# Starting the first expert's weight loads and high-part copies during the routing phase

A Trainium2 kernel in raw Bass, reviewed for correctness before it was run.

## The reference

~~~python
import jax, jax.numpy as jnp
from jax import lax
import numpy as np
D_MODEL = 1024
BATCH = 1
SEQ = 256
DEPTH = 1
DEC_BATCH = 1
DEC_SEQ = 1024
PAST_LEN = 128
GRID_W = 64
GLA_HEADS = 4
GLA_DK = 128
GLA_DV = 256
GLA_RANK = 16
GLA_GATE_NORM = 16.0
GLA_CHUNK = 64
GLA_QK = GLA_HEADS * GLA_DK
GLA_V = GLA_HEADS * GLA_DV
ATT_HEADS = 8
ATT_KV_HEADS = 2
ATT_HD = 128
ATT_Q = ATT_HEADS * ATT_HD
ATT_KV = ATT_KV_HEADS * ATT_HD
ROPE_THETA = 10000.0
Q_BLOCK = 128
N_EXPERTS = 16
CAPACITY_FACTOR = 2
EXPERT_FF = 2048
EPS = 1e-6
IN_SPLITS = (GLA_QK, GLA_QK, GLA_V, GLA_V, GLA_RANK, GLA_RANK, ATT_Q, ATT_KV, ATT_KV, D_MODEL, D_MODEL)
D_IN = GLA_QK * 2 + GLA_V * 2 + GLA_RANK * 2 + ATT_Q + ATT_KV * 2 + D_MODEL * 2
kernel_name = 'hybrid_gla_gqa_ec_encoder'
def _split_points():
    pts, acc = [], 0
    for w in IN_SPLITS[:-1]:
        acc += w
        pts.append(acc)
    return pts
def _rmsnorm(x, g):
    xf = x.astype(jnp.float32)
    y = xf * lax.rsqrt(jnp.mean(xf * xf, axis=-1, keepdims=True) + EPS) * g.astype(jnp.float32)
    return y.astype(x.dtype)
def _gla_one_direction(q, k, v, lg):
    B, H, S, dk = q.shape
    dv = v.shape[-1]
    C = GLA_CHUNK
    N = S // C
    q = q.reshape(B, H, N, C, dk)
    k = k.reshape(B, H, N, C, dk)
    v = v.reshape(B, H, N, C, dv)
    b = jnp.cumsum(lg.reshape(B, H, N, C, dk), axis=3)
    bT = b[:, :, :, -1:, :]
    q_t = q * jnp.exp(b)
    k_t = k * jnp.exp(-b)
    k_hat = k * jnp.exp(bT - b)
    mask = jnp.tril(jnp.ones((C, C), dtype=bool))
    A = jnp.where(mask, jnp.einsum('bhnid,bhnjd->bhnij', q_t, k_t), 0.0)
    o_intra = jnp.einsum('bhnij,bhnjv->bhniv', A, v)
    U = jnp.einsum('bhncd,bhncv->bhndv', k_hat, v)
    decay = jnp.exp(bT[:, :, :, 0, :])
    def step(state, inp):
        q_n, U_n, d_n = inp
        o_n = jnp.einsum('bhcd,bhdv->bhcv', q_n, state)
        return d_n[..., None] * state + U_n, o_n
    s0 = jnp.zeros((B, H, dk, dv), jnp.float32)
    _, o_inter = lax.scan(step, s0, (jnp.moveaxis(q_t, 2, 0), jnp.moveaxis(U, 2, 0), jnp.moveaxis(decay, 2, 0)))
    o = o_intra + jnp.moveaxis(o_inter, 0, 2)
    return o.reshape(B, H, S, dv)
def _gla_branch(q, k, v, g, r_f, r_b, w_gk_f, b_gk_f, w_gk_b, b_gk_b, gla_norm):
    B, S, _ = q.shape
    def heads(t, d):
        return t.reshape(B, S, GLA_HEADS, d).transpose(0, 2, 1, 3).astype(jnp.float32)
    qh = heads(q, GLA_DK) * (GLA_DK ** -0.5)
    kh = heads(k, GLA_DK)
    vh = heads(v, GLA_DV)
    lg_f = heads(jax.nn.log_sigmoid((r_f @ w_gk_f + b_gk_f).astype(jnp.float32)) / GLA_GATE_NORM, GLA_DK)
    lg_b = heads(jax.nn.log_sigmoid((r_b @ w_gk_b + b_gk_b).astype(jnp.float32)) / GLA_GATE_NORM, GLA_DK)
    o_f = _gla_one_direction(qh, kh, vh, lg_f)
    o_b = jnp.flip(_gla_one_direction(jnp.flip(qh, 2), jnp.flip(kh, 2), jnp.flip(vh, 2), jnp.flip(lg_b, 2)), 2)
    o = _rmsnorm(o_f + o_b, gla_norm)
    o = o.transpose(0, 2, 1, 3).reshape(B, S, GLA_V)
    return (o * jax.nn.silu(g.astype(jnp.float32))).astype(q.dtype)
def _axial_rope_tables(S):
    rows = S // GRID_W
    pos_r = jnp.repeat(jnp.arange(rows), GRID_W).astype(jnp.float32)
    pos_c = jnp.tile(jnp.arange(GRID_W), rows).astype(jnp.float32)
    half = ATT_HD // 2
    inv = ROPE_THETA ** (-jnp.arange(0, half, 2, dtype=jnp.float32) / half)
    ang = jnp.concatenate([pos_r[:, None] * inv, pos_c[:, None] * inv], axis=-1)
    return jnp.cos(ang), jnp.sin(ang)
def _apply_rope(x, cos, sin):
    xf = x.astype(jnp.float32).reshape(x.shape[:-1] + (ATT_HD // 2, 2))
    x0, x1 = xf[..., 0], xf[..., 1]
    out = jnp.stack([x0 * cos - x1 * sin, x0 * sin + x1 * cos], axis=-1)
    return out.reshape(x.shape)
def _gqa_branch(q, k, v, q_norm, k_norm):
    B, S, _ = q.shape
    G = ATT_HEADS // ATT_KV_HEADS
    qh = q.reshape(B, S, ATT_HEADS, ATT_HD).transpose(0, 2, 1, 3)
    kh = k.reshape(B, S, ATT_KV_HEADS, ATT_HD).transpose(0, 2, 1, 3)
    vh = v.reshape(B, S, ATT_KV_HEADS, ATT_HD).transpose(0, 2, 1, 3).astype(jnp.float32)
    cos, sin = _axial_rope_tables(S)
    qh = _apply_rope(_rmsnorm(qh, q_norm), cos, sin) * (ATT_HD ** -0.5)
    kh = _apply_rope(_rmsnorm(kh, k_norm), cos, sin)
    nb = S // Q_BLOCK
    qb = qh.reshape(B, ATT_KV_HEADS, G, nb, Q_BLOCK, ATT_HD).transpose(3, 0, 1, 2, 4, 5)
    def block(q_blk):
        s = jnp.einsum('bhgqd,bhkd->bhgqk', q_blk, kh)
        p = jax.nn.softmax(s, axis=-1)
        return jnp.einsum('bhgqk,bhkd->bhgqd', p, vh)
    o = lax.map(block, qb)
    o = o.transpose(1, 3, 4, 2, 0, 5)
    return o.reshape(B, S, ATT_Q).astype(q.dtype)
def _expert_choice_ffn(h, w_router, w_e_gate, w_e_up, w_e_down):
    B, S, D = h.shape
    T = B * S
    cap = CAPACITY_FACTOR * T // N_EXPERTS
    ht = h.reshape(T, D)
    aff = jax.nn.softmax((ht @ w_router).astype(jnp.float32), axis=-1)
    gate_vals, idx = lax.top_k(aff.T, cap)
    xe = ht[idx]
    hid = jax.nn.silu(jnp.einsum('ecd,edf->ecf', xe, w_e_gate)) * jnp.einsum('ecd,edf->ecf', xe, w_e_up)
    ye = jnp.einsum('ecf,efd->ecd', hid, w_e_down) * gate_vals[..., None].astype(h.dtype)
    out = jnp.zeros((T, D), ye.dtype).at[idx.reshape(-1)].add(ye.reshape(-1, D))
    return out.reshape(B, S, D).astype(h.dtype)
def _layer(x, norm_mix, w_in, w_gk_f, b_gk_f, w_gk_b, b_gk_b, gla_norm, q_norm, k_norm,
           w_o_gla, w_o_att, w_out, norm_ffn, w_router, w_e_gate, w_e_up, w_e_down):
    h = _rmsnorm(x, norm_mix)
    proj = h @ w_in
    gq, gk, gv, gg, r_f, r_b, aq, ak, av, z_a, z_b = jnp.split(proj, _split_points(), axis=-1)
    o_a = _gla_branch(gq, gk, gv, gg, r_f, r_b, w_gk_f, b_gk_f, w_gk_b, b_gk_b, gla_norm)
    o_b = _gqa_branch(aq, ak, av, q_norm, k_norm)
    merged = jax.nn.sigmoid(z_a) * (o_a @ w_o_gla) + jax.nn.sigmoid(z_b) * (o_b @ w_o_att)
    x = x + merged @ w_out
    x = x + _expert_choice_ffn(_rmsnorm(x, norm_ffn), w_router, w_e_gate, w_e_up, w_e_down)
    return x
def _trunk(x, params):
    for l in range(DEPTH):
        x = _layer(x, *[p[l] for p in params])
    return x
def setup_inputs(seed: int = 0) -> dict:
    key = jax.random.key(seed)
    ks = jax.random.split(key, 24)
    L = DEPTH
    def nrm(k, shape, scale):
        return jax.random.normal(k, shape, jnp.float32) * scale
    return {
        'x_prompt': nrm(ks[0], (BATCH, SEQ, D_MODEL), 1.0),
        'x_sample': nrm(ks[1], (DEC_BATCH, DEC_SEQ, D_MODEL), 1.0),
        'norm_mix': 1.0 + nrm(ks[2], (L, D_MODEL), 0.02),
        'w_in': nrm(ks[3], (L, D_MODEL, D_IN), D_MODEL ** -0.5),
        'w_gk_f': nrm(ks[4], (L, GLA_RANK, GLA_QK), GLA_RANK ** -0.5),
        'b_gk_f': nrm(ks[5], (L, GLA_QK), 0.1),
        'w_gk_b': nrm(ks[6], (L, GLA_RANK, GLA_QK), GLA_RANK ** -0.5),
        'b_gk_b': nrm(ks[7], (L, GLA_QK), 0.1),
        'gla_norm': 1.0 + nrm(ks[8], (L, GLA_DV), 0.02),
        'q_norm': 1.0 + nrm(ks[9], (L, ATT_HD), 0.02),
        'k_norm': 1.0 + nrm(ks[10], (L, ATT_HD), 0.02),
        'w_o_gla': nrm(ks[11], (L, GLA_V, D_MODEL), GLA_V ** -0.5),
        'w_o_att': nrm(ks[12], (L, ATT_Q, D_MODEL), ATT_Q ** -0.5),
        'w_out': nrm(ks[13], (L, D_MODEL, D_MODEL), D_MODEL ** -0.5),
        'norm_ffn': 1.0 + nrm(ks[14], (L, D_MODEL), 0.02),
        'w_router': nrm(ks[15], (L, D_MODEL, N_EXPERTS), D_MODEL ** -0.5),
        'w_e_gate': nrm(ks[16], (L, N_EXPERTS, D_MODEL, EXPERT_FF), D_MODEL ** -0.5),
        'w_e_up': nrm(ks[17], (L, N_EXPERTS, D_MODEL, EXPERT_FF), D_MODEL ** -0.5),
        'w_e_down': nrm(ks[18], (L, N_EXPERTS, EXPERT_FF, D_MODEL), EXPERT_FF ** -0.5),
    }
def reference(x_prompt, x_sample, norm_mix, w_in, w_gk_f, b_gk_f, w_gk_b, b_gk_b, gla_norm, q_norm, k_norm,
              w_o_gla, w_o_att, w_out, norm_ffn, w_router, w_e_gate, w_e_up, w_e_down):
    params = (norm_mix, w_in, w_gk_f, b_gk_f, w_gk_b, b_gk_b, gla_norm, q_norm, k_norm,
              w_o_gla, w_o_att, w_out, norm_ffn, w_router, w_e_gate, w_e_up, w_e_down)
    y_prompt = _trunk(x_prompt, params)
    y_sample = _trunk(x_sample, params)
    return (y_prompt, y_sample)
_drawn_inputs = setup_inputs
def setup_inputs(seed=0):
    import zlib
    import numpy as np
    out = dict(_drawn_inputs(seed))
    spreads = {}
    factors = {'norm_mix': 3.031,
     'b_gk_f': 3.864,
     'b_gk_b': 3.975,
     'gla_norm': 5.108,
     'q_norm': 8.0,
     'k_norm': 8.0,
     'norm_ffn': 3.506}
    for name, (base, spread) in spreads.items():
        noise = np.random.default_rng([zlib.crc32(name.encode()), seed]).standard_normal(out[name].shape)
        drawn = base * np.exp(spread * noise) if base else spread * noise
        out[name] = __import__('jax').numpy.asarray(drawn.astype(out[name].dtype))
    for name, factor in factors.items():
        out[name] = (out[name] * factor).astype(out[name].dtype)
    return out
~~~

## The kernel before

This version passed the check below.

Parts that the change does not touch are left out, as marked.

~~~python
from contextlib import ExitStack
import numpy as np
import concourse.bass as bass
from concourse import mybir
ALU = mybir.AluOpType
ACT = mybir.ActivationFunctionType
AX = mybir.AxisListType
F32 = mybir.dt.float32
F32R = mybir.dt.float32r
BF16 = mybir.dt.bfloat16
U32 = mybir.dt.uint32
U8 = mybir.dt.uint8
P = 128
D = 1024
TS, TP = 1024, 256
T = TS + TP
NT, NTS = T // P, TS // P
KC = D // P
GRID_W = 64
GH, DK, DV, RANK, CH = 4, 128, 256, 16, 64
NCH, NCHS = T // CH, TS // CH
GATE_NORM = 16.0
AH, KVH, HD = 8, 2, 128
GR = AH // KVH
HEADS = AH + KVH
NE, FF = 16, 2048
CS, CP = 2 * TS // NE, 2 * TP // NE
CT = CS + CP
EPS = 1e-6
UW = 512
MU = UW // P
NB, NA = 7, 6
G_Q, G_KV, G_V, G_G = 0, 2, 3, 5
C_Q, C_K, C_ZA, C_ZB = 0, 512, 1024, 2048
TOK3 = [(0, 512), (512, 1024), (1024, T)]
CR = 8
ST = 16
class Phase:
    def __init__(self, nc, ctx, tag):
        self.nc, self.ctx, self.tag, self.counted, self.stores = nc, ctx, tag, [], []
        self.passed = self.ctx.enter_context(nc.semaphore(f"{tag}_passed"))
    def sb(self, name, shape, dt=F32):
        return self.ctx.enter_context(self.nc.sbuf_tensor(f"{self.tag}_{name}", shape, dt))
    def ps(self, name, shape):
        return self.ctx.enter_context(self.nc.psum_tensor(f"{self.tag}_{name}", shape, F32))
    def landed(self, name, n=1):
        s = [self.nc.alloc_semaphore(f"{self.tag}_{name}{i}") for i in range(n)]
        return s if n > 1 else s[0]
    def stored(self, name, n):
        s = [self.ctx.enter_context(self.nc.semaphore(f"{self.tag}_{name}{i}")) for i in range(n)]
        self.stores += s
        return s
    def done(self, *names):
        s = [self.ctx.enter_context(self.nc.semaphore(f"{self.tag}_{n}")) for n in names]
# ... lines 55 to 86 left out
def project(nc, x, w_cols, norm_mix, qk_norms, cos, sin, cst, act_hl, proj_t, proj_c, rT, ss):
    with ExitStack() as ctx:
# ... lines 89 to 105 left out
        HH = HEADS // 2
# ... lines 107 to 111 left out
        WIDTHS = [HD >> i for i in range(1, HD.bit_length())]
        HSTEPS = 10 + len(WIDTHS)
# ... lines 114 to 129 left out
        with nc.Block() as block:
# ... lines 131 to 201 left out
            def _(act):
# ... lines 203 to 222 left out
                def hi(s, landed):
                    act.wait_ge(w_in[s], landed)
                    act.activation(whi[:, s], raw[:, s], ACT.Copy).then_inc(w_hi, 1)
                def evac(q, s, use, src, width):
                    act.wait_ge(p_full, CR + q + 1)
                    act.wait_ge(stored[s], ST + 16 * use)
                    act.activation(stage[:, s, 0:width], src, ACT.Copy).then_inc(p_out, 1)
                def evac_tok(n):
                    for t in range(NT):
# ... lines 232 to 241 left out
                act.wait_ge(r_in, 16)
                act.activation(rhi[:], rraw[:], ACT.Copy).then_inc(r_hi, 1)
                hi(1, 16)
                with act.Fori(0, NB // 2) as i:
# ... lines 246 to 259 left out
                for d in range(2):
                    act.wait_ge(p_full, CR + tok_n + chan_n + 1)
                    act.activation(rT[d][:], ps_c[0:RANK, d].rearrange("p c n -> p (c n)")[:, 0:T], ACT.Copy).then_inc(p_out, 1)
            @block.vector
            def _(dve):
# ... lines 265 to 278 left out
                def lo(s, n):
                    dve.wait_ge(w_hi, CR + n + 1)
                    dve.tensor_tensor(wlo[:, s], raw[:, s], whi[:, s].bitcast(F32), ALU.subtract).then_inc(w_lo, 1)
                norm(0, 0)
                tiles(dve, tile_lo, lambda: lo(0, 0))
# ... lines 284 to 329 left out
def keys(nc, proj_t, ss, inv, cst, kT, vv):
    with ExitStack() as ctx:
        ph = Phase(nc, ctx, "ky")
        W = KVH * HD
# ... lines 334 to 340 left out
        with nc.Block() as block:
# ... lines 342 to 348 left out
            def _(act):
# ... lines 350 to 352 left out
                act.wait_ge(kv_in[1], 16)
                act.activation(vv[:, 0], kv[:, :, W:2 * W], ACT.Copy).then_inc(v_hi, 1)
                act.wait_ge(turned, CR + 1)
                act.activation(kT[:, 0], ps[:], ACT.Copy).then_inc(k_hi, 1)
            @block.vector
            def _(dve):
# ... lines 359 to 368 left out
                dve.wait_ge(k_hi, CR + 1)
                dve.tensor_tensor(kT[:, 1], ps[:], kT[:, 0].bitcast(F32), ALU.subtract).then_inc(k_lo, 1)
            @block.tensor
            def _(pe):
# ... lines 373 to 379 left out
def attention(nc, proj_t, inv, cst, kT, vv, act_hl):
    with ExitStack() as ctx:
# ... lines 382 to 393 left out
        QT = (5, 7)
# ... lines 395 to 422 left out
        with nc.Block() as block:
# ... lines 424 to 439 left out
            def _(act):
                def q_high(n, g):
                    act.wait_ge(q_tp, CR + 2 * n + g + 1)
                    act.activation(qT[:, 0, GR * g:GR * g + GR], ps_q[:], ACT.Copy).then_inc(q_hi, 1)
                def exp(n, h, L):
                    H, s = 8 * n + h, h % 2
                    act.wait_ge(s_max, CR + H + 1)
                    act.wait_ge(p_tp, CR + 2 * H - 2)
                    act.activation(prob[:, s, 0:L], ps_s[:, s, 0:L], ACT.Exp, bias=nmax[:, s:s + 1],
                                   accum_out=rsum[:, s:s + 1]).then_inc(s_exp, 1)
                def high(n, h, L):
                    H, hb = 8 * n + h, L // P // 2
                    for j in range(2):
                        act.wait_ge(p_tp, CR + 2 * H + j + 1)
                        act.wait_ge(o_full, CR + 4 * n + h // 2 - 1)
                        act.activation(pT[:, 0, h // 2 % 2, hb * j:hb * j + hb, h % 2], ps_p[:, j, 0:hb], ACT.Copy).then_inc(p_hi, 1)
                def out_high(n, u, L):
                    dst, src = out_slots(n, u)
                    act.wait_ge(o_full, CR + 4 * n + u + 1)
                    act.activation(dst[0], src, ACT.Copy).then_inc(o_hi, 1)
                def body(n, L, more):
                    for h in range(AH):
# ... lines 462 to 475 left out
            def _(dve):
# ... lines 477 to 480 left out
                def row_max(n, h, L):
                    H, s = 8 * n + h, h % 2
                    dve.wait_ge(s_full, CR + H + 1)
                    dve.wait_ge(s_exp, CR + H - 1)
                    dve.tensor_reduce(nmax[:, s:s + 1], ps_s[:, s, 0:L], AX.X, ALU.max, negate=True).then_inc(s_max, 1)
                def scale(n, h, L):
                    H, s = 8 * n + h, h % 2
# ... lines 488 to 491 left out
                def low(n, h, L):
                    H, hb = 8 * n + h, L // P // 2
                    for j in range(2):
                        dve.wait_ge(p_hi, CR + 2 * H + j + 1)
                        dst = slice(hb * j, hb * j + hb)
                        to = [pT[:, i, h // 2 % 2, dst, h % 2] for i in range(2)]
                        dve.tensor_tensor(to[1], ps_p[:, j, 0:hb], to[0].bitcast(F32), ALU.subtract).then_inc(p_lo, 1)
                def out_low(n, u, L):
                    dst, src = out_slots(n, u)
# ... lines 501 to 522 left out
            def _(pe):
# ... lines 524 to 529 left out
                def scores(n, h, L):
                    H = 8 * n + h
# ... lines 532 to 575 left out
def mix(nc, tag, act_hl, w, z_rows, out, add=None):
    with ExitStack() as ctx:
        ph = Phase(nc, ctx, tag)
        WC = 2 * P
# ... lines 580 to 588 left out
        NU, PU = D // WC, WC // P
# ... lines 590 to 593 left out
        with nc.Block() as block:
# ... lines 595 to 603 left out
            def _(pool):
                for u, s in units:
                    pool.wait_ge(w_lo, CR + u - 1)
                    pool.dma_start(raw[:, s], w_d[:, :, u * WC:(u + 1) * WC]).then_inc(w_in[s], 16)
                    for t in range(u * PU, (u + 1) * PU):
                        pool.wait_ge(gated, CR + t - 1)
# ... lines 610 to 614 left out
            def _(act):
                def high(u, s):
                    act.wait_ge(w_in[s], 16 * (u // 2) + 16)
                    if u >= 2:
                        act.wait_ge(full, CR + (u - 1) * PU * 3)
                    act.activation(whl[0][:, s], raw[:, s], ACT.Copy).then_inc(w_hi, 1)
                high(0, 0)
                for t, s, u, m in tiles:
# ... lines 623 to 628 left out
            def _(dve):
                def low(u, s):
                    dve.wait_ge(w_hi, CR + u + 1)
                    dve.tensor_tensor(whl[1][:, s], raw[:, s], whl[0][:, s].bitcast(F32), ALU.subtract).then_inc(w_lo, 1)
                low(0, 0)
                for t, s, u, m in tiles:
# ... lines 635 to 638 left out
                    dve.wait_ge(stored[s], ST + 16 * (t // 2))
                    dve.tensor_tensor(o[:, s], ps[:, s, 0:3].rearrange("p c n -> p (c n)")[:, 0:T], sig[:, s], ALU.mult).then_inc(gated, 1)
                    if add is not None:
                        dve.wait_ge(gated, CR + t + 1)
# ... lines 643 to 653 left out
def gla(nc, proj_t, proj_c, wg, bg, g_norm, masks, rT, cst, act_hl):
    with ExitStack() as ctx:
# ... lines 656 to 666 left out
        S = ph.sb("states", [P, 2, NCH - 1, DV])
        A = ph.sb("A", [P, 2, 2, P])
# ... lines 669 to 684 left out
        NU = NCH - 2
# ... lines 686 to 697 left out
        with nc.Block() as block:
            @block.sync
            def _(sp):
# ... lines 701 to 703 left out
                with sp.Fori(0, GH) as i:
# ... lines 705 to 710 left out
                    for d in range(2):
                        sp.dma_start(wgate[:, d], wg[d][:, bass.ds(i * DK, DK)]).then_inc(w_in, 16)
                        sp.dma_start(bias[:, d:d + 1], bg[d].rearrange("o (p u) -> (o p) u", u=1)[bass.ds(i * DK, DK)]).then_inc(w_in, 16)
                    sp.wait_ge(o_full, CR + NT * i)
                    sp.wait_ge(o_ready, CR + NT * i)
# ... lines 716 to 743 left out
            def _(act):
                def gates_in(i, d):
                    act.wait_ge(w_in, 64 * i + 64)
                    act.wait_ge(e_done, CR + 3 * (2 * i + d))
                    act.wait_ge(gates, CR + 2 * i + d + 1)
# ... lines 749 to 767 left out
                def k_hat_out(i, d):
                    act.wait_ge(kh_tp, CR + 2 * i + d + 1)
                    act.activation(khT[:], kh_ps, ACT.Copy).then_inc(kh_out, 1)
                def body(i, last):
                    soft_ln(i, 0)
# ... lines 773 to 780 left out
                    act.activation(g[:], g[:], ACT.Silu).then_inc(silu_done, 1)
                    def high(t):
                        act.wait_ge(o_tp, CR + NT * i + t + 1)
                        act.activation(act_hl[:, 0, bass.ds(2 * i, 2), t * P:(t + 1) * P], t_ps, ACT.Copy).then_inc(o_hi, 1)
                    for t in range(NT):
                        n, s = NT * i + t, t % 2
# ... lines 787 to 889 left out
            def _(pe):
                def gate_logits(i, d):
                    pe.wait_ge(w_in, 64 * i + 64)
                    pe.wait_ge(z_done, CR + 2 * i + d)
                    for c, (a, w) in enumerate(TOK3):
# ... lines 895 to 954 left out
def finish_mixer(nc, x, merged, w_out, norm_ffn, w_router, cst, y, h2, affT):
    with ExitStack() as ctx:
        ph = Phase(nc, ctx, "fm")
        WC = 256
        NU = D // WC
# ... lines 960 to 990 left out
        with nc.Block() as block:
            @block.sync
            def _(sp):
                ph.start(sp)
                for u in range(NU):
                    sp.dma_start(raw[:, u], w_d[:, :, u * WC:(u + 1) * WC]).then_inc(w_in[u], 16)
                def body(n, s, i):
                    sp.wait_ge(x1_done, CR + n + 1)
# ... lines 999 to 1016 left out
            def _(act):
                def high(n, s, i):
                    act.wait_ge(m_in[s], 16 * i + 16)
                    act.wait_ge(x_full, CR + n - 1)
                    act.activation(mhl[0][:, s], mg[:, s], ACT.Copy).then_inc(m_hi, 1)
                def aff_out(n):
                    act.wait_ge(a_tp, CR + n + 1)
                    act.activation(affT[:, bass.ds(n * P, P)], ps_a[0:NE, 0:P], ACT.Copy).then_inc(a_out, 1)
                def body(n, s, i):
                    if not last(n, 2):
# ... lines 1027 to 1034 left out
                    act.wait_ge(r_full, CR + n)
                    act.activation(hT[:], ps_h[:], ACT.Copy).then_inc(h_out, 1)
                    if not first(n):
                        aff_out(n - 1)
                    act.wait_ge(r_max, CR + n + 1)
                    act.activation(aff[:], ps_r[:, 0:NE], ACT.Exp, bias=rmax[:], accum_out=rsum[:]).then_inc(r_exp, 1)
                high(0, 0, 0)
                for u in range(NU):
                    act.wait_ge(w_in[u], 16)
                    act.activation(whl[0][:, :, u * WC:(u + 1) * WC], raw[:, u], ACT.Copy).then_inc(w_hi, 1)
                high(1, 1, 0)
                tiles(act, body)
                aff_out(NT - 1)
            @block.vector
            def _(dve):
# ... lines 1050 to 1053 left out
                for u in range(NU):
                    cols = slice(u * WC, (u + 1) * WC)
                    dve.wait_ge(w_hi, CR + u + 1)
                    dve.tensor_tensor(whl[1][:, :, cols], raw[:, u], whl[0][:, :, cols].bitcast(F32), ALU.subtract).then_inc(w_lo, 1)
                low(1, 1)
                dve.wait_ge(c_in, 32)
                def body(n, s, i):
# ... lines 1061 to 1071 left out
                    dve.wait_ge(r_full, CR + n + 1)
                    dve.tensor_reduce(rmax[:], ps_r[:, 0:NE], AX.X, ALU.max, negate=True).then_inc(r_max, 1)
                    dve.wait_ge(r_exp, CR + n + 1)
                    dve.reciprocal(rinv[:], rsum[:]).then_inc(r_inv, 1)
# ... lines 1076 to 1079 left out
            def _(pe):
# ... lines 1081 to 1089 left out
                def turn_aff(n):
                    pe.wait_ge(a_done, CR + n + 1)
                    pe.wait_ge(a_out, CR + n)
                    pe.transpose(ps_a[0:NE, 0:P], aff[:], cst["ident"]).then_inc(a_tp, 1)
                def body(n, s, i):
                    if not last(n, 1):
# ... lines 1096 to 1098 left out
                    pe.wait_ge(hn_done, CR + n + 1)
                    pe.wait_ge(h_out, CR + n)
                    for k in range(KC):
                        tr = pe.transpose(ps_h[:, k], hn[:, s, k * P:(k + 1) * P], cst["ident"])
                    tr.then_inc(h_tp, 1)
                    if not last(n, 1):
                        products(n + 1, 1 - s, 1)
                    pe.wait_ge(h_out, CR + n + 1)
                    for k in range(KC):
                        mm = pe.matmul(ps_r[:, 0:NE], hT[:, k], wr[:, k], start=k == 0, stop=k == KC - 1)
                    mm.then_inc(r_full, 1)
                for half in range(2):
                    pe.wait_ge(w_lo, CR + (half + 1) * NU // 2)
                    products(0, 0, half)
                pe.wait_ge(c_in, 32)
                tiles(pe, body)
                turn_aff(NT - 1)
        ph.clear()
def choose(nc, affT, cst, slots_i, slots_g, slots_q):
    with ExitStack() as ctx:
        ph = Phase(nc, ctx, "tk")
        HW, ROWS = TS // 2, 3 * 32
        vals = ph.sb("aff", [ROWS, HW])
        lists = ph.sb("lists", [ROWS, 4, CS])
        idx, offset = ph.sb("idx", [ROWS, CS], U32), ph.sb("offset", [ROWS, 1])
        a_first, diff = ph.sb("a_first", [CS, NE]), ph.sb("diff", [CS, NE])
        b_sb = ph.sb("b", [CS, 2, NE])
        quarter = ph.sb("quarter", [P, 1])
        ps = ph.ps("ps", [P, 4, 512])
        moved_in = ph.landed("moved_in")
        step, filled, conv, turned, out = ph.done("step", "filled", "conv", "tp", "out")
        parts = [(0, HW), (HW, TS), (TS, T)]
        with nc.Block() as block:
            @block.sync
            def _(sp):
                ph.start(sp)
                sp.wait_ge(filled, CR + 1)
                for i, (a, b) in enumerate(parts):
                    sp.dma_start(vals[32 * i:32 * i + NE, 0:b - a], affT[:, a:b]).then_inc(moved_in, 16)
            @block.vector
            def _(dve):
                dve.memset(vals[:], -1.0).then_inc(filled, 1)
                for i, (a, _b) in enumerate(parts):
                    dve.memset(offset[32 * i:32 * i + 32], float(a)).then_inc(filled, 1)
                for j in range(4):
                    dve.memset(quarter[CP * j:CP * j + CP], float(j)).then_inc(filled, 1)
                dve.wait_ge(moved_in, 16 * len(parts))
                for r in range(CS // 8):
                    k, v8 = CR + 3 * r, lists[:, 0, r * 8:r * 8 + 8]
                    dve.wait_ge(step, k)
                    dve.max(v8, vals[:]).then_inc(step, 1)
                    dve.wait_ge(step, k + 1)
                    dve.max_index(idx[:, r * 8:r * 8 + 8], v8, vals[:]).then_inc(step, 1)
                    dve.wait_ge(step, k + 2)
                    dve.match_replace(vals[:], v8, vals[:], -1.0).then_inc(step, 1)
# ... lines 1154 to 1161 left out
                for j in range(1, 4):
                    dve.tensor_copy(lists[64:96, 0:2, CP * j:CP * j + CP], lists[64:96, 0:2, 0:CP]).then_inc(conv, 1)
                dve.wait_ge(turned, CR + 4)
                (a_val, a_row), (b_val, b_row) = ([ps[0:CS, j + q, c:c + NE] for q in range(2)] for j, c in ((0, 0), (2, 32)))
                for q, src in enumerate((b_val, b_row)):
                    dve.tensor_copy(b_sb[:, q], src).then_inc(out, 1)
                dve.tensor_copy(slots_g[1][:], ps[:, 0, 64:64 + NE]).then_inc(out, 1)
                dve.tensor_copy(slots_i[1][:], ps[0:CP, 1, 64:64 + NE]).then_inc(out, 1)
                dve.tensor_scalar(slots_q[:], ps[:, 1, 64:64 + NE], 4.0, quarter[:], ALU.mult, ALU.add).then_inc(out, 1)
                dve.wait_ge(out, CR + 5)
                dve.tensor_tensor(a_first[:], a_val, b_sb[:, 0], ALU.is_ge).then_inc(out, 1)
                dve.tensor_tensor(slots_g[0][:], a_val, b_sb[:, 0], ALU.max).then_inc(out, 1)
                dve.tensor_tensor(diff[:], a_row, b_sb[:, 1], ALU.subtract).then_inc(out, 1)
                dve.wait_ge(out, CR + 8)
                dve.tensor_tensor(diff[:], diff[:], a_first[:], ALU.mult).then_inc(out, 1)
                dve.wait_ge(out, CR + 9)
                dve.tensor_tensor(slots_i[0][:], diff[:], b_sb[:, 1], ALU.add).then_inc(out, 1)
                dve.wait_ge(out, CR + 10)
            @block.tensor
            def _(pe):
                pe.wait_ge(conv, CR + 6)
                for j in range(4):
                    pe.transpose(ps[0:CS, j, 0:ROWS], lists[:, j], cst["ident"][0:ROWS, 0:ROWS]).then_inc(turned, 1)
        ph.clear()
def experts(nc, h2, y, w_gate, w_up, w_down, slots_i, slots_g, slots_q, cst):
    with ExitStack() as ctx:
        ph = Phase(nc, ctx, "ex")
        HF, QW = FF // 2, FF // 8
        UNITS, PHASES, PU = 24, 6, 4
        NRAW, NHL, LEAD = 8, 4, 3
        FC = HF // P
        TURNS, STURNS = 9, 6
        XT = 3
        raw = ph.sb("w_raw", [P, NRAW, 2, HF])
        whl = [ph.sb(n, [P, NHL, 2, HF], F32R) for n in ("w_hi", "w_lo")]
        xe = [ph.sb(f"xe{j}", [n, D]) for j, n in enumerate((CS, CP))]
        xS, xP = ph.sb("xS", [P, 2, KC, CS], F32R), ph.sb("xP", [P, KC, CP])
        hidS, hidP = ph.sb("hidS", [P, 2, 2 * FC, CS], F32R), ph.sb("hidP", [P, 2, 2, P])
        sgS, sgP = ph.sb("silu_s", [CS, HF]), ph.sb("silu_p", [P, QW])
        hS, hP = ph.sb("hidden_s", [CS, HF]), ph.sb("hidden_p", [P, QW])
        yS, yP = ph.sb("ye_s", [CS, D]), ph.sb("ye_p", [P, QW])
        gate = [ph.sb(f"gate{j}", [P, 1]) for j in range(2)]
        rows_x = [ph.sb(f"rows_x{j}", [n, 1], U32) for j, n in enumerate((CS, CP))]
        rows_y = [ph.sb(f"rows_y{j}", [P, 1], U32) for j in range(2)]
        ps_s, ps_p, ps_t = ph.ps("ps_s", [P, 2, HF]), ph.ps("ps_p", [P, 2, 512]), ph.ps("ps_t", [P, 2, 512])
        w_in, x_in = ph.landed("w_in", NRAW), ph.landed("x_in", 2)
        w_hi, w_lo, u_done, p_full = ph.done("w_hid", "w_lod", "u_done", "p_full")
        act_s, act_p, dve_s, dve_p = ph.done("act_s", "act_p", "dve_s", "dve_p")
        turned, turn_hi, turn_out = ph.done("turned", "turn_hi", "turn_out")
        row_x, row_y, gate_set = ph.done("row_x", "row_y", "gate_set")
        scattered = ph.landed("scattered", 2)
        y_q = y.rearrange("t (c d) -> (t c) d", c=4)
        gu_d = [w.rearrange("e (k p) c -> p e k c", p=P) for w in (w_gate, w_up)]
        dn_d = w_down.rearrange("e (k p) c -> p e k c", p=P)
        def experts_of(eng, body):
            with eng.Fori(0, NE - 1) as e:
                body(e, False)
            body(NE - 1, True)
        with nc.Block() as block:
            @block.sync
            def _(sp):
                ph.start(sp)
                with sp.Fori(0, NE) as e:
                    one = bass.ds(e, 1)
                    for f in range(PHASES):
                        sp.wait_ge(p_full, CR + PHASES * e + f - 1)
                        ph.settle(sp)
                        for i in range(PU):
                            j, k = PU * f + i, slice(2 * i, 2 * i + 2)
                            sp.wait_ge(w_lo, CR + UNITS * e + j - NRAW + 1)
                            if f < 4:
                                src = gu_d[f % 2][:, one, k, f // 2 * HF:(f // 2 + 1) * HF]
                            else:
                                src = dn_d[:, one, (f - 4) * FC + 2 * i:(f - 4) * FC + 2 * i + 2]
                            sp.dma_start(raw[:, j % NRAW], src.rearrange("p e k c -> p (e k) c")).then_inc(w_in[j % NRAW], 16)
            @block.gpsimd
            def _(pool):
                def gather(e):
                    for j in range(2):
                        pool.tensor_copy(rows_x[j][:], slots_i[j][:, bass.ds(e, 1)]).then_inc(row_x, 1)
                    pool.wait_ge(row_x, CR + 2 * e + 2)
                    ph.settle(pool)
                    for j in range(2):
                        pool.indirect_dma_start(xe[j][:], None, h2, bass.IndirectOffsetOnAxis(ap=rows_x[j][:, 0:1], axis=0)).then_inc(x_in[j], 16)
                def body(e, last):
                    if not last:
                        for j in range(2):
                            pool.wait_ge(x_in[j], 16 * e + 16)
                        pool.wait_ge(turned, CR + XT + TURNS * e)
                        gather(e + 1)
                    for j, src in enumerate(slots_g):
                        pool.tensor_copy(gate[j][:], src[:, bass.ds(e, 1)]).then_inc(gate_set, 1)
                    for j, src in enumerate((slots_i[0], slots_q)):
                        pool.tensor_copy(rows_y[j][:], src[:, bass.ds(e, 1)]).then_inc(row_y, 1)
# ... lines 1256 to 1267 left out
            def _(act):
                def high(e, j):
                    e, j = (e, j) if j < UNITS else (e + 1, j - UNITS)
                    act.wait_ge(w_in[j % NRAW], 16 * (UNITS // NRAW * e + j // NRAW) + 16)
                    act.wait_ge(u_done, CR + UNITS * e + j - NHL + 1)
                    act.activation(whl[0][:, j % NHL], raw[:, j % NRAW], ACT.Copy).then_inc(w_hi, 1)
                def turn_high(e, n, dst, slot):
                    act.wait_ge(turned, CR + XT + TURNS * e + n + 1)
                    act.activation(dst, ps_t[:, slot].rearrange("p (k t) -> p k t", t=CS), ACT.Copy).then_inc(turn_hi, 1)
                def body(e, last):
                    for j in range(UNITS):
# ... lines 1279 to 1286 left out
                                turn_high(e, 7 + r, xS[:, 0, 4 * r:4 * r + 4], (7 + r) % 2)
                        f = j // PU
                        if f % 2 == 0 and j % PU == 0:
                            act.wait_ge(p_full, CR + PHASES * e + f + 1)
                            act.wait_ge(dve_p, CR + 3 * e + f // 2)
                            if f < 4:
                                act.activation(sgP[:], ps_p[:, 0, 0:QW], ACT.Silu).then_inc(act_p, 1)
                            else:
                                act.wait_ge(gate_set, CR + 2 * e + 2)
                                act.activation(yP[:], ps_p[:, 0, 0:QW], ACT.Copy, scale=gate[1][:]).then_inc(act_p, 1)
                        if f % 2 == 0 and j % PU == PU - 1:
                            act.wait_ge(u_done, CR + UNITS * e + j + 1)
                            act.wait_ge(dve_s, CR + 3 * e + f // 2)
                            if f < 4:
                                act.activation(sgS[:], ps_s[:, 0], ACT.Silu).then_inc(act_s, 1)
                            else:
                                act.activation(yS[:], ps_s[:, 0], ACT.Copy, scale=gate[0][:]).then_inc(act_s, 1)
                for r in range(2):
                    if r < LEAD:
                        high(0, r)
                    act.wait_ge(turned, CR + r + 2)
                    act.activation(xS[:, 0, 4 * r:4 * r + 4], ps_t[:, 1 - r].rearrange("p (k t) -> p k t", t=CS), ACT.Copy).then_inc(turn_hi, 1)
                for r in range(2, LEAD):
                    high(0, r)
                experts_of(act, body)
            @block.vector
            def _(dve):
                def low(e, j):
                    e, j = (e, j) if j < UNITS else (e + 1, j - UNITS)
                    dve.wait_ge(w_hi, CR + UNITS * e + j + 1)
                    dve.tensor_tensor(whl[1][:, j % NHL], raw[:, j % NRAW], whl[0][:, j % NHL].bitcast(F32), ALU.subtract).then_inc(w_lo, 1)
                def turn_low(his, dst, slot, src):
                    dve.wait_ge(turn_hi, CR + his)
                    dve.tensor_tensor(dst, ps_t[:, slot].rearrange("p (k t) -> p k t", t=CS), src.bitcast(F32), ALU.subtract).then_inc(turn_out, 1)
                def body(e, last):
                    q, h = XT + TURNS * e, 2 + STURNS * e
                    for j in range(UNITS):
                        if not (last and j + LEAD >= UNITS):
                            low(e, j + LEAD)
                        for f, at in ((0, 9), (1, 17)):
                            if j == at:
                                dve.wait_ge(turned, CR + q + 3 * f + 1)
                                dve.tensor_copy(hidP[:, f].rearrange("p c t -> p (c t)"), ps_t[:, 3 * f % 2, 0:2 * P]).then_inc(turn_out, 1)
                            for r in range(2):
                                if j == at + 1 + r:
                                    k = slice(f * FC + 4 * r, f * FC + 4 * r + 4)
                                    turn_low(h + 2 * f + r + 1, hidS[:, 1, k], (3 * f + r + 1) % 2, hidS[:, 0, k])
                        if j == 21 and not last:
                            dve.wait_ge(turned, CR + q + 7)
                            dve.tensor_copy(xP[:].rearrange("p k t -> p (k t)"), ps_t[:, 0, 0:KC * CP]).then_inc(turn_out, 1)
                        for r in range(2):
                            if j == 22 + r and not last:
                                turn_low(h + 4 + r + 1, xS[:, 1, 4 * r:4 * r + 4], (7 + r) % 2, xS[:, 0, 4 * r:4 * r + 4])
                        f = j // PU
                        if f % 2 == 1 and j % PU == 0:
                            dve.wait_ge(p_full, CR + PHASES * e + f + 1)
                            dve.wait_ge(act_p, CR + 3 * e + f // 2 + 1)
                            if f < 4:
                                dve.wait_ge(turned, CR + q + f // 2)
                                dve.tensor_tensor(hP[:], sgP[:], ps_p[:, 1, 0:QW], ALU.mult).then_inc(dve_p, 1)
                            else:
                                dve.scalar_tensor_tensor(out=yP[:], in0=ps_p[:, 1, 0:QW], scalar=gate[1][:], in1=yP[:],
                                                         op0=ALU.mult, op1=ALU.add).then_inc(dve_p, 1)
                        if f % 2 == 1 and j % PU == PU - 1:
                            dve.wait_ge(u_done, CR + UNITS * e + j + 1)
                            dve.wait_ge(act_s, CR + 3 * e + f // 2 + 1)
                            if f < 4:
                                dve.wait_ge(turned, CR + q + 3 * (f // 2))
                                dve.tensor_tensor(hS[:], sgS[:], ps_s[:, 1], ALU.mult).then_inc(dve_s, 1)
                            else:
                                dve.scalar_tensor_tensor(out=yS[:], in0=ps_s[:, 1], scalar=gate[0][:], in1=yS[:],
                                                         op0=ALU.mult, op1=ALU.add).then_inc(dve_s, 1)
                dve.wait_ge(turned, CR + 1)
                dve.tensor_copy(xP[:].rearrange("p k t -> p (k t)"), ps_t[:, 0, 0:KC * CP]).then_inc(turn_out, 1)
                for r in range(2):
                    low(0, r)
# ... lines 1363 to 1367 left out
            def _(pe):
# ... lines 1369 to 1396 left out
                def prompt(e, f, x):
                    for k in range(2 * PU):
                        j = PU * f + k // 2
                        if k % 2 == 0:
                            pe.wait_ge(w_in[j % NRAW], 16 * (UNITS // NRAW * e + j // NRAW) + 16)
                        for c in range(4):
                            mm = pe.matmul(ps_p[CP * c:CP * c + CP, f % 2, 0:QW], x(k, c), raw[:, j % NRAW, k % 2, QW * c:QW * c + QW],
# ... lines 1404 to 1451 left out
def program(nc, dram):
    with ExitStack() as ctx:
        ident = ctx.enter_context(nc.sbuf_tensor("identity", [P, P], F32))
        eps = ctx.enter_context(nc.sbuf_tensor("eps", [P, 3], F32))
        slots_i = [ctx.enter_context(nc.sbuf_tensor(f"slots_i{j}", [n, NE], U32)) for j, n in enumerate((CS, CP))]
        slots_g = [ctx.enter_context(nc.sbuf_tensor(f"slots_g{j}", [P, NE], F32)) for j in range(2)]
        slots_q = ctx.enter_context(nc.sbuf_tensor("slots_q", [P, NE], U32))
        scratch = lambda name, shape: nc.dram_tensor(name, shape, F32, kind="Internal").ap()
# ... lines 1460 to 1462 left out
        consts_in = ctx.enter_context(nc.semaphore("consts_in"))
        eps_set = ctx.enter_context(nc.semaphore("eps_set"))
        with nc.Block() as block:
            @block.sync
            def _(sp):
                sp.dma_start(ident[:], dram["ident"]).then_inc(consts_in, 16)
                sp.wait_ge(consts_in, 16)
            @block.vector
# ... lines 1471 to 1475 left out
        with ExitStack() as mixer:
            act_hl = mixer.enter_context(nc.sbuf_tensor("act_hl", [P, 2, KC, T], F32R))
            rT = [mixer.enter_context(nc.sbuf_tensor(f"codes{d}", [RANK, T], F32)) for d in range(2)]
            ss = mixer.enter_context(nc.sbuf_tensor("head_squares", [P, NT, HEADS], F32))
            project(nc, dram["x"], dram["w_cols"], dram["norm_mix"], (dram["q_norm"], dram["k_norm"]), dram["cos"], dram["sin"],
                    cst, act_hl, proj_t, proj_c, rT, ss)
            with ExitStack() as kvs:
                kT = kvs.enter_context(nc.sbuf_tensor("kT", [P, 2, KVH, T], F32R))
                vv = kvs.enter_context(nc.sbuf_tensor("vv", [P, 2, NT, KVH * HD], F32R))
                inv = kvs.enter_context(nc.sbuf_tensor("head_inverses", [P, NT, HEADS], F32))
                keys(nc, proj_t, ss, inv, cst, kT, vv)
                attention(nc, proj_t, inv, cst, kT, vv, act_hl)
            mix(nc, "ma", act_hl, dram["w_o_att"], proj_c[C_ZB:C_ZB + D], att_g)
            gla(nc, proj_t, proj_c, (dram["w_gk_f"], dram["w_gk_b"]), (dram["b_gk_f"], dram["b_gk_b"]),
                dram["gla_norm"], dram["masks"], rT, cst, act_hl)
            mix(nc, "mg", act_hl, dram["w_o_gla"], proj_c[C_ZA:C_ZA + D], merged, add=att_g)
        with ExitStack() as router:
            affT = router.enter_context(nc.sbuf_tensor("affT", [NE, T], F32))
            finish_mixer(nc, dram["x"], merged, dram["w_out"], dram["norm_ffn"], dram["w_router"], cst, dram["y"], h2, affT)
            choose(nc, affT, cst, slots_i, slots_g, slots_q)
        experts(nc, h2, dram["y"], dram["w_e_gate"], dram["w_e_up"], dram["w_e_down"], slots_i, slots_g, slots_q, cst)
W_IN_ORDER = [(3104, 4128), (4128, 4640), (1024, 2048), (2048, 3072), (0, 1024), (4640, 6688), (3072, 3104)]
def rope_tables():
    pos = np.concatenate([np.arange(TS), np.arange(TP)])
    half = HD // 2
    inv = (10000.0 ** (-np.arange(0, half, 2, dtype=np.float32) / half)).astype(np.float32)
    ang = np.concatenate([(pos // GRID_W).astype(np.float32)[:, None] * inv,
                          (pos % GRID_W).astype(np.float32)[:, None] * inv], axis=1)
    return np.cos(ang), np.sin(ang)
def chunk_masks():
    j, i = np.arange(P)[:, None], np.arange(P)[None, :]
    same = j // CH == i // CH
    return np.stack([same & (i >= j), same & (i <= j)]).astype(np.float32)
def kernel(**inputs):
    import concourse.bacc as _bacc
    from concourse import mybir as _mybir
    from concourse.bass_utils import run_bass_kernel_spmd as _run
    given = {k: np.asarray(v) for k, v in inputs.items()}
    cos, sin = rope_tables()
# ... lines 1515 to 1525 left out
    dram = {k: nc.dram_tensor(k, v.shape, _mybir.dt.from_np(v.dtype), kind="ExternalInput").ap() for k, v in arrays.items()}
    dram["y"] = nc.dram_tensor("y", (T, D), _mybir.dt.from_np(np.dtype("float32")), kind="ExternalOutput").ap()
# ... lines 1528 to 1531 left out
~~~

## The change

The routing phase `choose` leaves the DMA queues and the Scalar engine almost idle, while the expert phase opens by waiting for weights. The change allocates the expert buffers first and runs `choose` inside `experts`. There the sync engine issues the first eight weight loads and the Scalar engine makes the first three high parts while the top-k runs. The expert PSUM tensors are allocated only after `choose` has released its own, and the weight loop resumes at phase 2 of expert 0 before looping over the other experts.

~~~diff
--- before.py
+++ after.py
@@ -1113,9 +1113,9 @@
                 pe.wait_ge(c_in, 32)
                 tiles(pe, body)
                 turn_aff(NT - 1)
         ph.clear()
-def choose(nc, affT, cst, slots_i, slots_g, slots_q):
+def choose(nc, affT, cst, slots_i, slots_g, slots_q, start_weights, first_high):
     with ExitStack() as ctx:
         ph = Phase(nc, ctx, "tk")
         HW, ROWS = TS // 2, 3 * 32
         vals = ph.sb("aff", [ROWS, HW])
@@ -1131,8 +1131,9 @@
         with nc.Block() as block:
             @block.sync
             def _(sp):
                 ph.start(sp)
+                start_weights(sp)
                 sp.wait_ge(filled, CR + 1)
                 for i, (a, b) in enumerate(parts):
                     sp.dma_start(vals[32 * i:32 * i + NE, 0:b - a], affT[:, a:b]).then_inc(moved_in, 16)
             @block.vector
@@ -1176,15 +1177,18 @@
                 dve.tensor_tensor(diff[:], diff[:], a_first[:], ALU.mult).then_inc(out, 1)
                 dve.wait_ge(out, CR + 9)
                 dve.tensor_tensor(slots_i[0][:], diff[:], b_sb[:, 1], ALU.add).then_inc(out, 1)
                 dve.wait_ge(out, CR + 10)
+            @block.scalar
+            def _(act):
+                first_high(act)
             @block.tensor
             def _(pe):
                 pe.wait_ge(conv, CR + 6)
                 for j in range(4):
                     pe.transpose(ps[0:CS, j, 0:ROWS], lists[:, j], cst["ident"][0:ROWS, 0:ROWS]).then_inc(turned, 1)
         ph.clear()
-def experts(nc, h2, y, w_gate, w_up, w_down, slots_i, slots_g, slots_q, cst):
+def experts(nc, affT, h2, y, w_gate, w_up, w_down, slots_i, slots_g, slots_q, cst):
     with ExitStack() as ctx:
         ph = Phase(nc, ctx, "ex")
         HF, QW = FF // 2, FF // 8
         UNITS, PHASES, PU = 24, 6, 4
@@ -1202,9 +1206,8 @@
         yS, yP = ph.sb("ye_s", [CS, D]), ph.sb("ye_p", [P, QW])
         gate = [ph.sb(f"gate{j}", [P, 1]) for j in range(2)]
         rows_x = [ph.sb(f"rows_x{j}", [n, 1], U32) for j, n in enumerate((CS, CP))]
         rows_y = [ph.sb(f"rows_y{j}", [P, 1], U32) for j in range(2)]
-        ps_s, ps_p, ps_t = ph.ps("ps_s", [P, 2, HF]), ph.ps("ps_p", [P, 2, 512]), ph.ps("ps_t", [P, 2, 512])
         w_in, x_in = ph.landed("w_in", NRAW), ph.landed("x_in", 2)
         w_hi, w_lo, u_done, p_full = ph.done("w_hid", "w_lod", "u_done", "p_full")
         act_s, act_p, dve_s, dve_p = ph.done("act_s", "act_p", "dve_s", "dve_p")
         turned, turn_hi, turn_out = ph.done("turned", "turn_hi", "turn_out")
@@ -1212,19 +1215,29 @@
         scattered = ph.landed("scattered", 2)
         y_q = y.rearrange("t (c d) -> (t c) d", c=4)
         gu_d = [w.rearrange("e (k p) c -> p e k c", p=P) for w in (w_gate, w_up)]
         dn_d = w_down.rearrange("e (k p) c -> p e k c", p=P)
+        def start_weights(sp):
+            ph.start(sp)
+            for j in range(NRAW):
+                f, k = j // PU, slice(2 * (j % PU), 2 * (j % PU) + 2)
+                sp.dma_start(raw[:, j], gu_d[f][:, 0:1, k, 0:HF].rearrange("p e k c -> p (e k) c")).then_inc(w_in[j], 16)
+        def first_high(act):
+            for j in range(LEAD):
+                act.wait_ge(w_in[j], 16)
+                act.activation(whl[0][:, j], raw[:, j], ACT.Copy).then_inc(w_hi, 1)
+        choose(nc, affT, cst, slots_i, slots_g, slots_q, start_weights, first_high)
+        ps_s, ps_p, ps_t = ph.ps("ps_s", [P, 2, HF]), ph.ps("ps_p", [P, 2, 512]), ph.ps("ps_t", [P, 2, 512])
         def experts_of(eng, body):
             with eng.Fori(0, NE - 1) as e:
                 body(e, False)
             body(NE - 1, True)
         with nc.Block() as block:
             @block.sync
             def _(sp):
-                ph.start(sp)
-                with sp.Fori(0, NE) as e:
+                def phases(e, which):
                     one = bass.ds(e, 1)
-                    for f in range(PHASES):
+                    for f in which:
                         sp.wait_ge(p_full, CR + PHASES * e + f - 1)
                         ph.settle(sp)
                         for i in range(PU):
                             j, k = PU * f + i, slice(2 * i, 2 * i + 2)
@@ -1233,8 +1246,11 @@
                                 src = gu_d[f % 2][:, one, k, f // 2 * HF:(f // 2 + 1) * HF]
                             else:
                                 src = dn_d[:, one, (f - 4) * FC + 2 * i:(f - 4) * FC + 2 * i + 2]
                             sp.dma_start(raw[:, j % NRAW], src.rearrange("p e k c -> p (e k) c")).then_inc(w_in[j % NRAW], 16)
+                phases(0, range(NRAW // PU, PHASES))
+                with sp.Fori(1, NE - 1) as e:
+                    phases(e, range(PHASES))
             @block.gpsimd
             def _(pool):
                 def gather(e):
                     for j in range(2):
@@ -1301,14 +1317,10 @@
                                 act.activation(sgS[:], ps_s[:, 0], ACT.Silu).then_inc(act_s, 1)
                             else:
                                 act.activation(yS[:], ps_s[:, 0], ACT.Copy, scale=gate[0][:]).then_inc(act_s, 1)
                 for r in range(2):
-                    if r < LEAD:
-                        high(0, r)
                     act.wait_ge(turned, CR + r + 2)
                     act.activation(xS[:, 0, 4 * r:4 * r + 4], ps_t[:, 1 - r].rearrange("p (k t) -> p k t", t=CS), ACT.Copy).then_inc(turn_hi, 1)
-                for r in range(2, LEAD):
-                    high(0, r)
                 experts_of(act, body)
             @block.vector
             def _(dve):
                 def low(e, j):
@@ -1491,10 +1503,9 @@
             mix(nc, "mg", act_hl, dram["w_o_gla"], proj_c[C_ZA:C_ZA + D], merged, add=att_g)
         with ExitStack() as router:
             affT = router.enter_context(nc.sbuf_tensor("affT", [NE, T], F32))
             finish_mixer(nc, dram["x"], merged, dram["w_out"], dram["norm_ffn"], dram["w_router"], cst, dram["y"], h2, affT)
-            choose(nc, affT, cst, slots_i, slots_g, slots_q)
-        experts(nc, h2, dram["y"], dram["w_e_gate"], dram["w_e_up"], dram["w_e_down"], slots_i, slots_g, slots_q, cst)
+            experts(nc, affT, h2, dram["y"], dram["w_e_gate"], dram["w_e_up"], dram["w_e_down"], slots_i, slots_g, slots_q, cst)
 W_IN_ORDER = [(3104, 4128), (4128, 4640), (1024, 2048), (2048, 3072), (0, 1024), (4640, 6688), (3072, 3104)]
 def rope_tables():
     pos = np.concatenate([np.arange(TS), np.arange(TP)])
     half = HD // 2
~~~

## The check

The check is the build for the chip, then a run in the instruction-level simulator with its race detector on. The run must end, and the outputs must be finite and agree with the reference within bounds. The ways it can end:

A. it passes
B. a data race: two accesses to the same memory (SBUF, PSUM or DRAM) that nothing orders, a PSUM bank conflict among them
C. a semaphore race: a wait that different increments can meet, or an increment or clear that is not ordered with a wait and can change what the wait sees
D. deadlock or hang: instructions wait on each other for ever, whether the build finds the cycle, the simulator stops, or the run times out
E. NaN or inf turns up in an output or on the way
F. wrong values: finite, but they differ from the reference by more than the check allows
G. a read of memory that was never written or still holds another tile's data, or an access out of bounds
H. the build refuses the kernel: no space, an operand or instruction that the hardware rules do not allow, or a check of the builder such as low-precision accumulation
I. the chip stops the program with an error

## The review, before the run

**SBUF space.** The expert buffers now coexist with `affT` and the routing buffers.
- `raw` is 64 KiB per partition and the two `whl` are 64 KiB together.
- `xe`, `xS` and `xP` take 17 KiB, `hidS` and `hidP` 18 KiB, and the silu, hidden and ye buffers 15 KiB. That is about 178 KiB.
- `affT` adds 5 KiB, the `choose` buffers about 5 KiB and the globals about 1 KiB, for roughly 189 KiB.
- The Trainium skill's SBUF page leaves about 208 KiB usable, so it fits.

**PSUM.** `ps_s`, `ps_p` and `ps_t` need 4 + 2 + 2 = 8 banks, and `choose` needs 4. Because the expert tensors are created after `choose(...)` returns, the two sets never coexist. During `choose` the added Scalar work touches only SBUF.

**Early writes into `raw`.** These bytes belonged to `finish_mixer`. Its block end and `ph.clear()` come first, and other phases likewise begin with `ph.start(sp)` followed by loads. The scoped store semaphores have to be drained before they are cleared, though that code is not shown. `vals` and `affT` are disjoint from `raw`.

**Counter initialisation.** `start_weights` calls the expert phase's `ph.start(sp)` before its DMAs. The Scalar engine increments `w_hi` only after `act.wait_ge(w_in[j], 16)`, so initialisation precedes those increments. All `done()` semaphores exist by then, and the old `ph.start(sp)` is gone, so the credit is not given twice. Clearing the routing phase should affect only its own list; this rests on hidden code.

**Slots and counts for expert 0.**
- `start_weights` fills slots 0..7 from `gu_d[0]` and `gu_d[1]`, columns `0:HF`, the same sources as old phases 0 and 1.
- The skipped waits were trivial: `p_full` at `CR - 1` and `CR`, and `w_lo` at most at `CR`.
- `phases(0, range(2, 6))` resumes at j = 8 with `p_full >= CR + 1` and `w_lo >= CR + 1`. That protects slot 0 from PE and DVE.
- Each `w_in[j]` receives 3 × 16 per expert, as before.

**Scalar sequence.** `first_high` produces units 0, 1 and 2. The body continues with `high(e, j + LEAD)`, starting at unit 3 with `u_done >= CR`. DVE's `low` still expects `CR + j + 1`, so the `w_hi` totals match. Removing the old calls leaves the Scalar engine only the `turned` waits before its loop, so no new cycle appears.

**Routing progress.** The sync engine issues the weights before waiting for `filled`, and DVE fills independently. The three `affT` moves may land later, which costs time only. The skill's DMA page treats a full increment of 16 as landed data, and each slot has its own semaphore with one load in flight.

**Numerics and reads.** The same bytes, casts and order are used, and nothing is read before its `w_in`. The slot lists are complete before the second block.

**Least trust: `with sp.Fori(1, NE - 1) as e`.** Every other visible loop starts at 0, so none shows whether the second argument is a trip count or an exclusive end.
- As a count, it gives 15 trips, e = 1..15, exactly what remains after expert 0.
- As an exclusive end, it stops at e = 14. `w_in[0]` would then end at 16 × 3 × 15 = 720, while the Scalar prefetch for expert 15 needs 736. The result would be a hang.

The old `Fori(0, NE)` fits both readings. The bound was deliberately reduced by one as the start moved from 0 to 1, which fits a count. An author thinking of an exclusive end would have left `NE`. This favours the count reading but does not prove it.

Chances: A 0.73, B 0.03, C 0.03, D 0.15, E 0.01, F 0.01, G 0.01, H 0.02, I 0.01.

Forecast: A

## The result

The version deadlocked.

~~~text
DeadlockException: Deadlock detected!
simulate(): machine quiescent with 14 timeline(s) still parked — deadlock:
  core 0 I-10751: parked on SemWait { wait: SyncWait { sync_type: semaphore, id: 102, ant_name: Some("ex_dve_s"), wait_mode: sem_ge_reg, wait_value: None, wait_reg: Some("Pool_tmp_10747") }, receive_overhead_ns: 8 }
  core 0 I-11267: parked on SemWait { wait: SyncWait { sync_type: semaphore, id: 114, ant_name: Some("ex_w_hid"), wait_mode: sem_ge_reg, wait_value: None, wait_reg: Some("DVE_tmp_11264") }, receive_overhead_ns: 7 }
  core 0 I-11269: parked on DeviceAcquire { device: Engine { engine: DVE, component: WAIT_STAGE }, role: OTHER, parts: DeviceParts { mask: 65535, mode: 0 } }
  core 0 I-12071: parked on DeviceAcquire { device: Engine { engine: PE, component: WAIT_STAGE }, role: OTHER, parts: DeviceParts { mask: 65535, mode: 0 } }
  core 0 I-12071: parked on SemWait { wait: SyncWait { sync_type: semaphore, id: 136, ant_name: Some("ex_turn_out"), wait_mode: sem_ge_reg, wait_value: None, wait_reg: Some("PE_tmp_12068") }, receive_overhead_ns: 29 }
  core 0 I-12072: parked on DeviceAcquire { device: Engine { engine: PE, component: WAIT_STAGE }, role: OTHER, parts: DeviceParts { mask: 65535, mode: 0 } }
  core 0 I-12073: parked on DeviceAcquire { device: Engine { engine: PE, component: WAIT_STAGE }, role: OTHER, parts: DeviceParts { mask: 65535, mode: 0 } }
  core 0 I-12074: parked on DeviceAcquire { device: Engine { engine: PE, component: WAIT_STAGE }, role: OTHER, parts: DeviceParts { mask: 65535, mode: 0 } }
  core 0 I-12076: parked on DeviceAcquire { device: Engine { engine: PE, component: WAIT_STAGE }, role: OTHER, parts: DeviceParts { mask: 65535, mode: 0 } }
  core 0 I-12680: parked on SemWait { wait: SyncWait { sync_type: semaphore, id: 97, ant_name: Some("barrier_Pool_Activation_PE_DVE_SP_release"), wait_mode: sem_ge_imm, wait_value: Some(1), wait_reg: None }, receive_overhead_ns: 0 }
  core 0 I-12960: parked on SemWait { wait: SyncWait { sync_type: semaphore, id: 128, ant_name: Some("ex_w_in0"), wait_mode: sem_ge_reg, wait_value: None, wait_reg: Some("Activation_tmp_10975") }, receive_overhead_ns: 4 }
  The program has branches, so an instruction said to be still to come may never run.
  Core 0: ACT is stuck at I-12960 (FusedRegOps, just before kernel.py:1289): ex_w_in0 (Sem128) is 720 and must be >= 736. Everything found on this core that adds to it has run; SP I-10625 (DMACopy, kernel.py:1249) is the last in program order.
[cut]
~~~

## The repair

A later version passed the same check. Against the failing version:

~~~diff
--- before.py
+++ after.py
@@ -1242,19 +1242,19 @@
                         for i in range(PU):
                             j, k = PU * f + i, slice(2 * i, 2 * i + 2)
                             sp.wait_ge(w_lo, CR + UNITS * e + j - NRAW + 1)
                             if f < 4:
                                 src = gu_d[f % 2][:, one, k, f // 2 * HF:(f // 2 + 1) * HF]
                             else:
                                 src = dn_d[:, one, (f - 4) * FC + 2 * i:(f - 4) * FC + 2 * i + 2]
                             sp.dma_start(raw[:, j % NRAW], src.rearrange("p e k c -> p (e k) c")).then_inc(w_in[j % NRAW], 16)
                 phases(0, range(NRAW // PU, PHASES))
-                with sp.Fori(1, NE - 1) as e:
+                with sp.Fori(1, NE) as e:
                     phases(e, range(PHASES))
             @block.gpsimd
             def _(pool):
                 def gather(e):
                     for j in range(2):
                         pool.tensor_copy(rows_x[j][:], slots_i[j][:, bass.ds(e, 1)]).then_inc(row_x, 1)
                     pool.wait_ge(row_x, CR + 2 * e + 2)
                     ph.settle(pool)
                     for j in range(2):
~~~

## Why

The fault is the bound of one loop on the sync engine: `with sp.Fori(1, NE - 1) as e`. The second argument of `Fori` is an exclusive end. With `NE` equal to 16 the loop therefore runs e = 1 to 14, and no line loads the weights of expert 15.

The count on slot 0 shows it. Each load there adds 16 to `w_in[0]`.
- `start_weights` loads unit 0 of expert 0, which adds 16.
- `phases(0, range(NRAW // PU, PHASES))` covers phases 2 to 5, units 8 to 23. Units 8 and 16 use slot 0, which adds 32, so the total is 48.
- Fourteen trips of the loop load units 0, 8 and 16 of one expert each, which adds 14 × 48 = 672, so the total is 720.

The waiter is the Scalar engine. `experts_of` runs `body(e, False)` for e = 0 to 14 and then `body(NE - 1, True)`. The body prefetches `LEAD` = 3 units ahead. At j = 21 of expert 14 the prefetch is unit 24, which `high` maps to unit 0 of expert 15. Its wait is `act.wait_ge(w_in[j % NRAW], 16 * (UNITS // NRAW * e + j // NRAW) + 16)`, which is 16 × 45 + 16 = 736.

The holder should have been the load in `phases` (kernel.py:1249), but it has run out of trips. The tool says the same: `ex_w_in0 (Sem128) is 720 and must be >= 736`, and `Everything found on this core that adds to it has run`. Line 1289, named beside it, is the `act.activation` of `high`. This is a wait that nothing can satisfy, not a circle of engines.

The other parked engines fit as followers.
- DVE waits on `ex_w_hid`, as `low` does for a high part that ACT never makes.
- DVE's `low` stands before the `turn_out` and the last `dve_s` increments in the same body. PE is parked on `ex_turn_out` and Pool on `ex_dve_s`.
- One timeline sits at the five-engine barrier. By elimination it is SP, which has issued all its loads.

The repair is a single line, `with sp.Fori(1, NE) as e`. The loop now runs e = 1 to 15. `w_in[0]` ends at 16 × 48 = 768, and the highest wait in `high`, for expert 15 and unit 16, is 16 × 47 + 16 = 768. This cures the fault, since the missing expert is really loaded. The same check then passed.

That pass also settles the meaning of the bound, because a trip count of `NE` would have reached expert 16, which does not exist. The repair leaves `start_weights`, `first_high`, the nested `choose` and the late PSUM allocation as they were, so none of them caused the failure.

The evidence does not give the register values of the DVE, PE and Pool waits. Most of the PE and Pool code is left out above, so their exact places in the chain are inferred.

## On a chip

It would hang on a chip too, because the code contains no further increment of `w_in[0]` to bring 720 up to 736. The Trainium skill, under "Debugging Trainium Hangs", lists an unsatisfiable set of semaphore waits among the causes of a kernel hang and an execution timeout as how it shows. No chip run is shown (not run).

## The review in hindsight

The review found the right line, gave it least trust, and computed both numbers the tool printed, 720 and 736. It then forecast A and left D at 0.15. It named the cause but chose another letter.

The step that went wrong is: "An author thinking of an exclusive end would have left `NE`." It took the suspect bound as evidence for its own correctness. A bound that is wrong under one reading cannot tell which reading holds.

The assumption was that the reduced bound is a trip count. No visible line supported it. The same text, `NE - 1`, stands in `eng.Fori(0, NE - 1)`, where it means leaving the last expert to the separate `body(NE - 1, True)`, so the figure alone says nothing of a count. The line directly above the loop, `range(NRAW // PU, PHASES)`, passes a start and an exclusive end. That is a hint for the other reading, not a proof.

The printed lines do not define `Fori`, and the review said that no visible loop shows which reading holds. For this open point the review had itself worked out a hang under one reading, and it was weighed by plausibility, not closed by a line.

The rest held. The slot contents, the `w_hi` totals, the PSUM order and the SBUF space were all as described, and the repaired version passes with those lines unchanged.

## What to carry to other kernels

When the first trip of a loop is peeled off, recount the producer's increments against the consumer's last wait, the prefetch into the next trip included. Here one missing trip left 720 against 736. A loop whose start moves off 0 exposes whether its second argument is an end or a count, which loops starting at 0 cannot show. Settle that from the builder's definition, not from the bound under review.
